# A change to a kernel

A Trainium2 kernel in raw Bass. Each change is traced through the code before it is run; then its result is given, and at the end why.

## The inputs

From the reference program:

~~~python
D_MODEL = 1024
BATCH = 1
SEQ = 512
DEPTH = 1
DEC_BATCH = 1
DEC_SEQ = 256
PAST_LEN = 128
SSM_EXPAND = 2
D_INNER = SSM_EXPAND * D_MODEL
SSM_HEAD_DIM = 64
SSM_HEADS = D_INNER // SSM_HEAD_DIM
SSM_GROUPS = 8
HEADS_PER_GROUP = SSM_HEADS // SSM_GROUPS
D_STATE = 128
CONV_K = 5
CHUNK = 128
CONV_CH = D_INNER + 2 * SSM_GROUPS * D_STATE
DT_MIN = 1e-3
DT_MAX = 1e-1
POOL_WIDTH = D_MODEL
POOL_WINDOWS = (2, 4, 8, 16)
POOL_GROUPS = len(POOL_WINDOWS)
POOL_GROUP_DIM = POOL_WIDTH // POOL_GROUPS
N_EXPERTS = 16
CAPACITY_FACTOR = 2
EXPERT_FF = 2816
EPS = 1e-6
IN_COLS = D_INNER + CONV_CH + 2 * SSM_HEADS + POOL_WIDTH + 2 * D_MODEL
kernel_name = "hybrid_ssd_pool_ec_encoder"
~~~

The reference program's inputs, by name, type and shape:

~~~text
x_prompt: float32 [1, 512, 1024]
x_sample: float32 [1, 256, 1024]
norm_mix_w: float32 [1, 1024]
w_in: float32 [1, 1024, 9280]
conv_w: float32 [1, 5, 4096]
conv_b: float32 [1, 4096]
dt_bias_f: float32 [1, 32]
dt_bias_b: float32 [1, 32]
a_log_f: float32 [1, 32]
a_log_b: float32 [1, 32]
d_skip: float32 [1, 32]
ssm_norm_w: float32 [1, 2048]
w_ssm_out: float32 [1, 2048, 1024]
w_pool: float32 [1, 4, 256, 256]
pool_scale: float32 [1, 1024]
w_o: float32 [1, 1024, 1024]
norm_ffn_w: float32 [1, 1024]
w_router: float32 [1, 1024, 16]
w_gate: float32 [1, 16, 1024, 2816]
w_up: float32 [1, 16, 1024, 2816]
w_down: float32 [1, 16, 2816, 1024]
norm_final_w: float32 [1024]
~~~

## The kernel

This version passes the check below. Parts that the changes do not touch are left out, as marked.

~~~python
from contextlib import ExitStack
import concourse.bass as bass
from concourse import mybir
F32 = mybir.dt.float32
F32R = mybir.dt.float32r
I32 = mybir.dt.int32
ALU = mybir.AluOpType
ACT = mybir.ActivationFunctionType
AX_X = mybir.AxisListType.X
P = 128
D = 1024
KD = D // P
SEQS = (512, 256)
T = sum(SEQS)
NT = T // P
NTP = SEQS[0] // P
G = 8
H = 4
HD = 64
GW = H * HD
NH = 2 * G * H
# ... lines 22 to 27 stand in the diff
POOL_IN = PB + SEQS[0] + 2 * PB + SEQS[1] + PB
E = 16
CAPS = tuple(2 * s // E for s in SEQS)
SLOTS = sum(CAPS)
FT = 2816 // P
UNITS = (2,) * 5 + (1,) + (2,) * 5 + (1,)
NU = len(UNITS)
RAW = 3
UT = max(UNITS)
UW = UT * P * (2 * KD + KD)
# ... lines 38 to 43 stand in the diff
BWD_STATE = {2: 0, 1: 1, 0: 2, 4: 3}
def chunk_col(c):
    return c * P + (4 if c >= NTP else 0)
def heads(ap):
    return ap.rearrange("p (h w) -> p h w", h=H)
def per_head(ap):
    return ap.unsqueeze(2).to_broadcast([P, H, HD])
class Steps:
    def __init__(self, eng, sem, base=0):
        self.eng, self.sem, self.base, self.n = eng, sem, base, 0
    def __call__(self, ins):
        ins.then_inc(self.sem, 1)
        self.n += 1
        self.eng.wait_ge(self.sem, self.base + self.n)
class Alloc:
    def __init__(self, nc, ctx):
        self.nc, self.ctx = nc, ctx
    def sb(self, name, shape, dt=F32):
        return self.ctx.enter_context(self.nc.sbuf_tensor(name, shape, dt))
    def ps(self, name, shape):
        return self.ctx.enter_context(self.nc.psum_tensor(name, shape, F32))
    def sem(self, name):
        return self.ctx.enter_context(self.nc.semaphore(name))
    def sems(self, *names):
        return [self.sem(n) for n in names]
def prepare(nc, A, cst, hT, head_tab, acs):
    with ExitStack() as ctx:
        a = Alloc(nc, ctx)
        ident, tri_f, tri_b, ones, neg_half = cst
# ... lines 73 to 80 left out
        bias = a.sb("bias", [P, NH])
# ... lines 82 to 93 left out
        m_x, m_xT, m_small, m_const, m_acs = a.sems("m_x", "m_xT", "m_small", "m_const", "m_acs")
        s_ssq, s_rstd, s_diag, s_bc, s_hT = a.sems("s_ssq", "s_rstd", "s_diag", "s_bc", "s_hT")
        s_dt, s_dve, s_act, s_cum, s_cumT, s_copy = a.sems("s_dt", "s_dve", "s_act", "s_cum", "s_cumT", "s_copy")
        s_neg, s_absv, s_ones, s_dA, s_de = a.sems("s_neg", "s_absv", "s_ones", "s_dA", "s_de")
# ... lines 98 to 124 left out
        def _(act):
# ... lines 126 to 139 left out
            act.activation(e[:], e[:], ACT.Exp).then_inc(s_act, 1)
            for d, src in enumerate((p_bc, p_T)):
                act.wait_ge(s_cumT, d + 1)
                act.activation(acT[:, d].rearrange("r c l -> r (c l)"), src[0:G * H, 0:T], ACT.Copy).then_inc(s_copy, 1)
            act.wait_ge(s_de, 1)
            act.activation(v[:], v[:], ACT.Exp).then_inc(s_act, 1)
            act.activation(z[:], acum[:], ACT.Exp).then_inc(s_act, 1)
            act.activation(q[:], tot[:], ACT.Exp).then_inc(s_act, 1)
        @block.tensor
        def _(pe):
# ... lines 150 to 153 left out
            mm.then_inc(s_bc, 1)
            pe.wait_ge(s_hT, KD)
            pe.wait_ge(m_small, 16)
            for c in range(NT):
                for k in range(KD):
                    mm = pe.matmul(cum(p_dt)[:, c, :], hT[:, k, c * P:(c + 1) * P], wdt[:, k, :],
                                   start=(k == 0), stop=(k == KD - 1))
            mm.then_inc(s_dt, 1)
            pe.wait_ge(s_dA, 3)
            for c in range(NT):
                for t, w in ((p_f, tri_f), (p_b, tri_b), (p_tot, ones)):
                    mm = pe.matmul(cum(t)[:, c, :], w[:], dA[:, c, :], start=True, stop=True)
            mm.then_inc(s_cum, 1)
            for d, (t, w) in enumerate(((p_bc, tri_f), (p_T, tri_b))):
                for c in range(NT):
                    mm = pe.matmul(t[0:G * H, c * P:(c + 1) * P], dAd[:, d, c, :], w[:],
                                   start=True, stop=True)
                mm.then_inc(s_cumT, 1)
        @block.vector
        def _(dve):
            dve.wait_ge(m_const, 96)
            dve.wait_ge(s_rstd, 2)
            for c in range(NT):
                ins = dve.tensor_scalar(diag[:, c, :], ident[:], rstd[:, c:c + 1], None, ALU.mult)
            ins.then_inc(s_diag, 1)
            dve.wait_ge(m_xT, 16)
            dve.wait_ge(s_bc, 1)
            for k in range(KD):
                dve.scalar_tensor_tensor(out=hT[:, k, :], in0=xT[:, k, :], scalar=nmix[:, k:k + 1],
                                         in1=p_bc[:, 0:T], op0=ALU.mult, op1=ALU.mult).then_inc(s_hT, 1)
# ... lines 184 to 211 left out
            dve.tensor_tensor(v[:], tot[:], acum[:], ALU.subtract).then_inc(s_de, 1)
            dve.tensor_copy(head_tab[:, :, ACUM], by_group(acum[:]))
# ... lines 214 to 218 left out
            dve.tensor_copy(head_tab[:, :, DC], by_group(q[:]))
def mixer(nc, A, cst, hT, head_tab, acs, ys):
    with ExitStack() as ctx:
# ... lines 222 to 234 stand in the diff
        xtok = a.sb("xtok", [P, NT, GW])
        btok = a.sb("btok", [P, NT, P])
        cbm = a.sb("cbm", [P, NT, 2, P])
        xdt = a.sb("xdt", [P, NT, 2, GW])
# ... lines 239 to 246 stand in the diff
        sqj = a.sb("sqj", [P, GW])
        ssq = a.sb("ssqg", [P, NT])
        rstd = a.sb("rstdg", [P, NT])
        yt = a.sb("yt", [P, 2, T])
        pp = [a.ps(f"pp{i}", [P, 1024]) for i in range(2)]
# ... lines 252 to 263 stand in the diff
        s_tr, s_xb, s_cbm, s_ct, s_xdt = a.sems("s_tr", "s_xb", "s_cbm", "s_ct", "s_xdt")
        s_ust, s_stm, s_st = a.sems("s_ust", "s_stm", "s_st")
        s_seg, s_exp, s_m, s_y = a.sems("s_seg", "s_exp", "s_m", "s_y")
        s_ycs, s_yc, s_yz = a.sems("s_ycs", "s_yc", "s_yz")
        s_sq, s_rs, s_yn, s_yt, s_yte = a.sems("s_sq", "s_rs", "s_yn", "s_yt", "s_yte")
        def is0(g):
            return isinstance(g, int) and g == 0
        block = ctx.enter_context(nc.Block())
# ... lines 272 to 278 stand in the diff
            with sp.Fori(1, G) as g:
                for j in range(4):
                    sp.wait_ge(s_proj, 6 * g + (j - 5))
                    sp.dma_start(wx[:, j], A["w_x"][g, j]).then_inc(s_wx[j], 16)
                sp.wait_ge(s_proj, 6 * g)
                sp.dma_start(wz[:], A["w_z"][g]).then_inc(s_wz, 16)
# ... lines 285 to 298 stand in the diff
                pool.sem_inc(s_go, 1)
                for lo, hi in ((0, NTP), (NTP, NT)):
                    col = chunk_col(lo)
                    ins = pool.tensor_copy(ct[:, lo:hi, :].rearrange("p c n -> p (c n)"),
                                           u[:, 3, col:col + (hi - lo) * P])
                ins.then_inc(s_ct, 1)
# ... lines 305 to 320 stand in the diff
                rs = Steps(pool, s_rs, 2 * gs)
                rs(pool.tensor_scalar(ssq[:], ssq[:], 1.0 / GW, EPS, ALU.mult, ALU.add))
                rs(pool.tensor_tensor(rstd[:], ssq[:], neg_half[:], ALU.pow))
            pool.memset(pad[:], 0.0).then_inc(s_zero, 1)
            ssd(0)
            with pool.Fori(1, G) as gs:
                ssd(gs)
        @block.scalar
# ... lines 329 to 338 stand in the diff
                    act.wait_ge(s_u, 4 * g + (j - 1))
                act.activation(th[:, j % 2, :], u[:, j, :], ACT.Tanh).then_inc(s_tanh, 1)
            def tanh_z(g, j):
# ... lines 342 to 361 stand in the diff
                    act.wait_ge(s_rs, 2 * gs)
# ... lines 363 to 472 stand in the diff
                    pe.matmul(poff[:, 0, :], ct[:, c, :], st[:, FWD_STATE[c], 0, :], start=True, stop=True)
                if c in BWD_STATE:
                    pe.matmul(poff[:, 1, :], ct[:, c, :], st[:, BWD_STATE[c], 1, :], start=True, stop=True)
# ... lines 476 to 520 stand in the diff
                if j == 0 and not is0(g):
                    dve.wait_ge(s_tr, 6 * g)
                    dve.wait_ge(s_ct, g)
# ... lines 524 to 533 stand in the diff
                        tap(ins)
                ins.then_inc(s_conv, 1)
            def silu(g, j):
                dve.wait_ge(s_tanh, 4 * g + (j + 1))
                dve.wait_ge(s_conv, 4 * g + (j + 1))
                dve.scalar_tensor_tensor(out=u[:, j, :], in0=th[:, j % 2, :], scalar=1.0, in1=u[:, j, :],
                                         op0=ALU.add, op1=ALU.mult).then_inc(s_u, 1)
            def gate(g, j):
                lo, hi = (0, NTP) if j == 4 else (NTP, NT)
                dve.wait_ge(s_zt, 2 * g + (j - 3))
                flat = zs[:, lo:hi, :].rearrange("p c w -> p (c w)")
                dve.scalar_tensor_tensor(out=flat, in0=flat, scalar=1.0, in1=pp[j % 2][:, 0:(hi - lo) * GW],
                                         op0=ALU.add, op1=ALU.mult).then_inc(s_zs, 1)
            def conv_params(g):
                if not is0(g):
                    dve.wait_ge(s_conv, 4 * g)
                dve.tensor_scalar(conv_par[:].unsqueeze(1), conv_tab[:, bass.ds(g, 1), :], 0.5, None, ALU.mult)\
                   .then_inc(s_cpar, 1)
                dve.wait_ge(s_cpar, g + 1)
# ... lines 553 to 601 stand in the diff
                dve.wait_ge(s_xdt, 6 * gs + (c + 1))
                dirs = [d for d, have in enumerate((FWD_STATE, BWD_STATE)) if c in have]
                for d in dirs:
                    ins = dve.tensor_tensor(heads(off[:, d, :]), heads(poff[:, d, :]),
# ... lines 606 to 612 stand in the diff
                dve.wait_ge(s_yc, 6 * gs + (c + 1))
                dve.wait_ge(s_zs, 2 * gs + 2)
                dve.scalar_tensor_tensor(out=y[:, c, :], in0=y[:, c, :], scalar=0.5, in1=zs[:, c, :],
                                         op0=ALU.mult, op1=ALU.mult).then_inc(s_yz, 1)
            def normed(gs):
                dve.wait_ge(s_rs, 2 * gs + 2)
                dve.wait_ge(s_yz, 6 * gs + NT)
                for c in range(NT):
# ... lines 621 to 670 stand in the diff
            for j in range(4):
                conv(0, j)
                silu(0, j)
            gate(0, 4)
            gate(0, 5)
            both(1, 0)
            with dve.Fori(2, G) as g:
                both(g, g - 1)
            both(None, G - 1)
def merge(nc, A, hT, ys, mT):
    with ExitStack() as ctx:
        a = Alloc(nc, ctx)
        yT = a.sb("yT", [P, G, 2, T])
        wg = a.sb("wg", [P, 6, KD, P])
# ... lines 685 to 690 stand in the diff
        pooled = a.sb("pooled", [P, 2, T])
        ya = a.sb("ya", [P, 2, T])
        ta = a.sb("ta", [P, 2, T])
# ... lines 694 to 700 stand in the diff
        s_mm, s_ev, s_zero, s_win, s_pool, s_half, s_out, s_mg = a.sems(
            "q_mm", "q_ev", "q_zero", "q_win", "q_pool", "q_half", "q_out", "q_mg")
        U, YA, GA, MX, GB = range(5)
        steps = sum(len(WINDOWS[:q + 1]) for q in range(NQ))
        block = ctx.enter_context(nc.Block())
# ... lines 706 to 711 stand in the diff
                        order = (U, GA, GB)[j // 2]
                        sp.wait_ge(s_mm, 10 * (q - 1) + 2 * order + j % 2 + 1)
                    sp.dma_start(wg[:, j], A["w_g"][q, j]).then_inc(s_wg[j], 16)
                    if j == 1:
# ... lines 716 to 719 left out
                        if q == 0:
                            sp.dma_start(yT[:], ys.rearrange("g p i t -> p g i t")).then_inc(m_y, 16)
# ... lines 722 to 726 left out
                        sp.dma_start(icnt[:], A["icnt"][q].partition_broadcast(P)).then_inc(m_ic, 16)
        @block.tensor
        def _(pe):
            n = 0
            def product(lhs, rhs, count):
# ... lines 732 to 734 left out
                for n0, n1 in ((0, SEQS[0]), (SEQS[0], T)):
                    for k in range(count):
                        mm = pe.matmul(pq[n % 4][:, n0:n1], lhs(k), rhs(k)[:, n0:n1],
                                       start=(k == 0), stop=(k == count - 1))
                mm.then_inc(s_mm, 1)
                n += 1
            for q in range(NQ):
# ... lines 742 to 748 stand in the diff
                for i in range(2):
                    pe.wait_ge(s_wg[2 + i], 16 * (q + 1))
                    product(lambda k: wg[:, 2 + i, k, :], lambda k: hT[:, k, :], KD)
# ... lines 752 to 759 left out
        def _(act):
# ... lines 761 to 763 left out
            for q in range(NQ):
                for kind in range(5):
# ... lines 766 to 769 left out
                    for i in range(2):
                        act.wait_ge(s_mm, n + 1)
                        src = pq[n % 4]
                        if kind == U:
                            act.activation(up[:, i, PB:PB + SEQS[0]], src[:, 0:SEQS[0]], ACT.Copy)
                            ins = act.activation(up[:, i, 3 * PB + SEQS[0]:3 * PB + T], src[:, SEQS[0]:T], ACT.Copy)
                        elif kind == YA:
                            ins = act.activation(ya[:, i, :], src[:, 0:T], ACT.Copy)
                        elif kind == MX:
                            ins = act.activation(mx[:, i, :], src[:, 0:T], ACT.Copy,
                                                 scale=pscale[:, 2 * q + i:2 * q + i + 1])
                        else:
                            dst = ta if kind == GA else tb
                            ins = act.activation(dst[:, i, :], src[:, 0:T], ACT.Tanh, scale=0.5)
                        ins.then_inc(s_ev, 1)
                        n += 1
        @block.gpsimd
        def _(pool):
            pool.memset(up[:], 0.0).then_inc(s_zero, 1)
            done = 0
            for q in range(NQ):
# ... lines 791 to 794 left out
                for s in range(q + 1):
# ... lines 796 to 800 left out
                    pool.tensor_tensor(dst[:, :, 0:length], src[:, :, 0:length], src[:, :, shift:shift + length],
                                       ALU.add).then_inc(s_win, 1)
                    done += 1
                    src = dst
        @block.vector
# ... lines 806 to 811 stand in the diff
                dve.wait_ge(s_win, done)
                dve.wait_ge(s_ev, 10 * q + 2)
                dve.wait_ge(m_ic, 16 * (q + 1))
# ... lines 815 to 817 left out
                parts = ((0, SEQS[0], PB), (SEQS[0], T, 3 * PB))
                for lo, hi, border in parts:
                    n = hi - lo
                    ins = dve.tensor_tensor(pooled[:, :, lo:hi], src[:, :, lo + border - half:lo + border - half + n],
                                            icnt[:, lo:hi].unsqueeze(1).to_broadcast([P, 2, n]), ALU.mult)
                ins.then_inc(s_out, 1)
                chained += 1
                dve.wait_ge(s_out, chained)
                for lo, hi, border in parts:
                    ins = dve.tensor_tensor(pooled[:, :, lo:hi], pooled[:, :, lo:hi],
                                            up[:, :, lo + border:hi + border], ALU.subtract)
                ins.then_inc(s_pool, 1)
                dve.wait_ge(s_ev, 10 * q + 2 * GA + 2)
                ins = dve.scalar_tensor_tensor(out=ya[:], in0=ta[:], scalar=1.0, in1=ya[:], op0=ALU.add, op1=ALU.mult)
                ins.then_inc(s_out, 1)
                dve.wait_ge(s_ev, 10 * q + 2 * GB + 2)
                ins = dve.scalar_tensor_tensor(out=mx[:], in0=tb[:], scalar=1.0, in1=mx[:], op0=ALU.add, op1=ALU.mult)
                ins.then_inc(s_out, 1)
                chained += 2
                dve.wait_ge(s_out, chained)
                dve.scalar_tensor_tensor(out=mT[:, 2 * q:2 * q + 2, :], in0=ya[:], scalar=0.5, in1=mx[:],
                                         op0=ALU.mult, op1=ALU.add).then_inc(s_mg, 1)
def router(nc, A, cst, mT, h2, xa, idx, aff):
    with ExitStack() as ctx:
        a = Alloc(nc, ctx)
        ident, tri_f, tri_b, ones, neg_half = cst
# ... lines 844 to 856 left out
        ROWS = 32 + E
# ... lines 858 to 873 left out
        m_c, s_st, r_wo = a.sems("m_c", "r_st", "r_wo")
        s_x = a.sems("r_x0", "r_x1")
        s_xa = a.sems("r_xa0", "r_xa1")
        s_h2 = a.sems("r_h20", "r_h21")
        s_o, s_x2, s_sq, s_rs, s_h, s_t, s_ht, s_l, s_pr, s_mx, s_e = a.sems(
            "r_o", "r_x2", "r_sq", "r_rs", "r_h", "r_t", "r_ht", "r_l", "r_pr", "r_mx", "r_e")
        s_c, s_pb, s_pt, s_ch, s_pos, s_posT, s_oh, s_ia, s_init = a.sems(
# ... lines 881 to 1054 left out
        ident = cst[0]
# ... lines 1056 to 1086 left out
        turned = p_x[:].rearrange("p (k s) -> p k s", k=KD)[:, :, 0:SLOTS]
# ... lines 1088 to 1223 left out
            def turn(e, u):
                n = NU * e + u
                pe.wait_ge(s_hid, n + 3)
                pe.wait_ge(s_hl, n + 1)
                for i in range(UNITS[u]):
                    mm = pe.transpose(p_h[u % 2][:, i * SLOTS:(i + 1) * SLOTS], hid[:, u % 2, i * P:(i + 1) * P],
                                      ident[0:SLOTS, 0:SLOTS])
                mm.then_inc(s_t, 1)
# ... lines 1232 to 1314 left out
    ys = nc.dram_tensor("ys", (G, P, 2, T), F32).ap()
# ... lines 1316 to 1319 left out
        cst = [a.sb(n, [P, P]) for n in ("ident", "tri_f", "tri_b", "ones")] + [a.sb("neg_half", [P, NT])]
# ... lines 1321 to 1324 left out
            hT = m.sb("hT", [P, KD, T])
# ... lines 1326 to 1334 left out
def kernel(**inputs):
# ... lines 1336 to 1359 left out
    nw = w["ssm_norm_w"][0].reshape(G, 2, P).transpose(2, 0, 1)
    skip = np.broadcast_to(w["d_skip"][0].reshape(1, G, H), (P, G, H))
    gate = w["w_gate"][0].reshape(E, KD, P, FT, P)
# ... lines 1363 to 1376 left out
    for win in WINDOWS:
        for s in SEQS:
            pos = np.arange(s)
            n = np.clip(pos + win - win // 2, 0, s) - np.clip(pos - win // 2, 0, s)
            counts.append(1.0 / n)
    arrays = {
        "x": x.reshape(NT, P, D),
        "xT": x.T.reshape(KD, P, T).transpose(1, 0, 2),
        "norm_mix": w["norm_mix_w"][0].reshape(KD, P).T,
        "w_dt": dtw.transpose(0, 1, 3, 2, 4).reshape(P, KD, NH),
        "dt_bias": by_head(w["dt_bias_f"][0], w["dt_bias_b"][0]),
        "a_log": by_head(w["a_log_f"][0], w["a_log_b"][0]),
# ... lines 1389 to 1395 stand in the diff
        "pool_scale": w["pool_scale"][0].reshape(KD, P).T,
        "w_o": w["w_o"][0].reshape(KD, P, D).transpose(1, 0, 2),
        "norm_ffn": w["norm_ffn_w"][0],
        "w_router": w["w_router"][0].reshape(KD, P, E).transpose(1, 0, 2),
        "w_e": w_e,
        "norm_final": w["norm_final_w"],
        "ident": np.eye(P, dtype=np.float32),
        "tri_f": tri.T,
# ... lines 1404 to 1410 left out
    A = {k[3:]: nc.dram_tensor(k, v.shape, _mybir.dt.from_np(v.dtype), kind="ExternalInput").ap()
         for k, v in arrays.items()}
# ... lines 1413 to 1416 left out
~~~

## The check

Each version is built for the chip and then run in the instruction-level simulator with its race detector on. The run must end, and the outputs must be finite and agree with the reference within bounds. A version can fail by a data race, a semaphore race, a deadlock, NaN or inf, wrong values, a read of memory that it has not written, or a refusal by the build. The simulator fills memory that was never written with NaN and refuses most reads of bytes that still belong to an earlier tile.

## Change 1, to the kernel above

~~~diff
--- before.py
+++ after.py
@@ -22,6 +22,7 @@
 TAPS = 5
 CONV_IN = 2 + SEQS[0] + 4 + SEQS[1] + 2
 CONV_OUT = CONV_IN - (TAPS - 1)
+PARTS = 4 * 3 + NT
 NQ = 4
 WINDOWS = (2, 4, 8, 16)
 PB = 8
@@ -38,6 +39,7 @@
 EPS = 1e-6
 ACUM, DT, DTDE, DS, DC = range(5)
 LOG_TERMS = 9
+DEC = 3
 STATE_STEPS = ((0, 3), (1, 2), (2, 1), (4, 5))
 STATE_FROM = (None, 0, 1, None)
 FWD_STATE = {1: 0, 2: 1, 3: 2, 5: 3}
@@ -222,13 +224,13 @@
         a = Alloc(nc, ctx)
         ident, tri_f, tri_b, ones, neg_half = cst
         conv_tab = a.sb("conv_tab", [P, G, 4 * (TAPS + 1)])
-        out_tab = a.sb("out_tab", [P, G, 2 + H])
+        skip_tab = a.sb("skip_tab", [P, G, H])
         conv_par = a.sb("conv_par", [P, 4 * (TAPS + 1)])
-        out_par = a.sb("out_par", [P, 2 + H])
+        skip = a.sb("skip", [P, H])
         head_par = a.sb("head_par", [P, 5, NT, 2 * H])
         wx = a.sb("wx", [P, 4, KD, P])
         wz = a.sb("wz", [P, KD, GW])
-        pad = a.sb("pad", [P, 4, CONV_IN])
+        pad = a.sb("pad", [P, 2, CONV_IN])
         u = a.sb("u", [P, 4, CONV_OUT])
         th = a.sb("th", [P, 2, CONV_OUT])
         ct = a.sb("ct", [P, NT, P])
@@ -239,8 +241,7 @@
         xw = a.sb("xw", [P, NT, 2, GW])
         st = a.sb("st", [P, len(STATE_STEPS), 2, GW])
         stt = a.sb("stt", [P, 2, GW])
-        bc = a.sb("bc", [P, 2, 2, H, P])
-        dec = a.sb("dec", [P, 2, 2, H, P])
+        dec = a.sb("dec", [P, DEC, 2, H, P])
         zs = a.sb("zs", [P, NT, GW])
         y = a.sb("y", [P, NT, GW])
         off = a.sb("off", [P, 2, GW])
@@ -252,12 +253,12 @@
         ptr = a.ps("ptr", [P, 3, P])
         pst = a.ps("pst", [P, 2, GW])
         poff = a.ps("poff", [P, 2, GW])
-        pdy = a.ps("pdy", [P, 2 * GW])
-        pdg, pyt = pdy[:, 0:GW], pdy[:, GW:2 * GW]
-        pcb = pdy[:, 0:P]
+        pdg = a.ps("pdg", [P, GW])
+        pyt = pst[:, 0, :]
+        pcb = (pdg[:, 0:P], poff[:, 0, 0:P])
         m_par, s_wz, s_ysp = a.sems("m_par", "s_wz", "s_ysp")
         s_wx = a.sems(*[f"s_wx{j}" for j in range(4)])
-        s_bc = a.sems("s_bc0", "s_bc1")
+        s_bc = a.sems(*[f"s_bc{i}" for i in range(DEC)])
         s_zero, s_go, s_hpar, s_cpar = a.sems("s_zero", "s_go", "s_hpar", "s_cpar")
         s_proj, s_pad, s_tap, s_conv, s_tanh, s_u = a.sems("s_proj", "s_pad", "s_tap", "s_conv", "s_tanh", "s_u")
         s_zt, s_zs = a.sems("s_zt", "s_zs")
@@ -272,7 +273,7 @@
         @block.sync
         def _(sp):
             sp.dma_start(conv_tab[:], A["conv_tab"]).then_inc(m_par, 16)
-            sp.dma_start(out_tab[:], A["out_tab"]).then_inc(m_par, 16)
+            sp.dma_start(skip_tab[:], A["d_skip"]).then_inc(m_par, 16)
             for j in range(4):
                 sp.dma_start(wx[:, j], A["w_x"][0, j]).then_inc(s_wx[j], 16)
             sp.dma_start(wz[:], A["w_z"][0]).then_inc(s_wz, 16)
@@ -285,14 +286,14 @@
         @block.gpsimd
         def _(pool):
             def load_bc(gs, c):
-                if not (is0(gs) and c < 2):
-                    pool.wait_ge(s_seg, 6 * gs + (c - 1))
-                pool.dma_start(bc[:, c % 2].rearrange("p d h l -> p (d h) l"),
+                if not (is0(gs) and c < DEC):
+                    pool.wait_ge(s_y, 6 * gs + (c - DEC + 1))
+                pool.dma_start(dec[:, c % DEC].rearrange("p d h l -> p (d h) l"),
                                acs[bass.ds(gs * 2 * H, 2 * H), c * P:(c + 1) * P].partition_broadcast(P))\
-                    .then_inc(s_bc[c % 2], 16)
+                    .then_inc(s_bc[c % DEC], 16)
             def ssd(gs):
-                load_bc(gs, 0)
-                load_bc(gs, 1)
+                for c in range(DEC):
+                    load_bc(gs, c)
                 pool.wait_ge(s_u, 4 * gs + 4)
                 if not is0(gs):
                     pool.wait_ge(s_y, 6 * gs)
@@ -305,16 +306,17 @@
                 pool.wait_ge(s_hpar, gs + 1)
                 if not is0(gs):
                     pool.wait_ge(s_ust, 4 * gs)
-                    pool.wait_ge(s_yt, 6 * gs)
                 for c in range(NT):
                     pool.wait_ge(s_xb, 6 * gs + (c + 1))
                     for d in range(2):
                         for dst, kind in ((xdt, DT), (xw, DTDE)):
                             pool.tensor_tensor(heads(dst[:, c, d, :]), heads(xtok[:, c, :]),
                                                per_head(head_par[:, kind, c, d * H:(d + 1) * H]), ALU.mult)
-                    pool.tensor_tensor(heads(y[:, c, :]), heads(xtok[:, c, :]), per_head(out_par[:, 2:2 + H]),
+                    if not is0(gs):
+                        pool.wait_ge(s_yt, 6 * gs + (c - 5))
+                    pool.tensor_tensor(heads(y[:, c, :]), heads(xtok[:, c, :]), per_head(skip[:]),
                                        ALU.mult).then_inc(s_xdt, 1)
-                for c in range(2, NT):
+                for c in range(DEC, NT):
                     load_bc(gs, c)
                 pool.wait_ge(s_sq, 6 * gs + NT)
                 pool.sem_inc(s_go, 1)
@@ -329,10 +331,11 @@
         def _(act):
             def to_pad(g, j):
                 act.wait_ge(s_proj, 6 * g + (j + 1))
-                if not is0(g):
-                    act.wait_ge(s_conv, 4 * g + (j - 3))
-                act.activation(pad[:, j, 2:2 + SEQS[0]], pp[j % 2][:, 0:SEQS[0]], ACT.Copy)
-                act.activation(pad[:, j, 6 + SEQS[0]:6 + T], pp[j % 2][:, SEQS[0]:T], ACT.Copy).then_inc(s_pad, 1)
+                if not (is0(g) and j < 2):
+                    act.wait_ge(s_conv, 4 * g + (j - 1))
+                act.activation(pad[:, j % 2, 2:2 + SEQS[0]], pp[j % 2][:, 0:SEQS[0]], ACT.Copy)
+                act.activation(pad[:, j % 2, 6 + SEQS[0]:6 + T], pp[j % 2][:, SEQS[0]:T], ACT.Copy)\
+                   .then_inc(s_pad, 1)
             def tanh_conv(g, j):
                 act.wait_ge(s_conv, 4 * g + (j + 1))
                 if not (is0(g) and j < 2):
@@ -342,20 +345,27 @@
                 lo, hi = (0, NTP) if j == 4 else (NTP, NT)
                 act.wait_ge(s_proj, 6 * g + (j + 1))
                 if not is0(g):
-                    act.wait_ge(s_yz, 6 * g)
+                    act.wait_ge(s_yz, 6 * g + (hi - NT))
                 act.activation(zs[:, lo:hi, :].rearrange("p c w -> p (c w)"), pp[j % 2][:, 0:(hi - lo) * GW],
                                ACT.Tanh, scale=0.5).then_inc(s_zt, 1)
-            def rows(gs):
-                if not is0(gs):
+            def rows(gs, c):
+                if c == 0 and not is0(gs):
                     act.wait_ge(s_xdt, 6 * gs)
                     act.wait_ge(s_ust, 4 * gs)
-                for c in range(NT):
-                    act.wait_ge(s_tr, 6 * gs + (c + 1))
-                    act.activation(xtok[:, c, :], ptr[:, 0:2, :].rearrange("p a b -> p (a b)"), ACT.Copy)
-                    act.activation(btok[:, c, :], ptr[:, 2, :], ACT.Copy).then_inc(s_xb, 1)
+                act.wait_ge(s_tr, 6 * gs + (c + 1))
+                act.activation(xtok[:, c, :], ptr[:, 0:2, :].rearrange("p a b -> p (a b)"), ACT.Copy)
+                act.activation(btok[:, c, :], ptr[:, 2, :], ACT.Copy).then_inc(s_xb, 1)
             def decay(gs, c):
+                act.wait_ge(s_bc[c % DEC], 16 * NT // DEC * gs + 16 * (c // DEC + 1))
+                act.wait_ge(s_hpar, gs + 1)
+                for d in range(2):
+                    for h in range(H):
+                        x = d * H + h
+                        ins = act.activation(dec[:, c % DEC, d, h, :], dec[:, c % DEC, d, h, :], ACT.Relu,
+                                             scale=-1.0, bias=head_par[:, ACUM, c, x:x + 1])
+                ins.then_inc(s_seg, 1)
                 act.wait_ge(s_seg, 6 * gs + (c + 1))
-                act.activation(dec[:, c % 2], dec[:, c % 2], ACT.Exp).then_inc(s_exp, 1)
+                act.activation(dec[:, c % DEC], dec[:, c % DEC], ACT.Exp, scale=-1.0).then_inc(s_exp, 1)
             def square(gs, c):
                 act.wait_ge(s_yz, 6 * gs + (c + 1))
                 if c == 0 and not is0(gs):
@@ -363,110 +373,122 @@
                 if not (is0(gs) and c == 0):
                     act.wait_ge(s_sq, 6 * gs + c)
                 act.activation(sqj[:], y[:, c, :], ACT.Square, accum_out=ssq[:, c:c + 1]).then_inc(s_sq, 1)
-            def y_out(gs):
-                act.wait_ge(s_hpar, gs + 1)
-                if not is0(gs):
-                    act.wait_ge(s_ysp, 16 * gs)
-                for c in range(NT):
-                    act.wait_ge(s_yt, 6 * gs + (c + 1))
-                    for i in range(2):
-                        ins = act.activation(yt[:, i, c * P:(c + 1) * P], pyt[:, i * P:(i + 1) * P], ACT.Copy,
-                                             scale=out_par[:, i:i + 1])
-                    ins.then_inc(s_yte, 1)
-                act.wait_ge(s_yte, 6 * gs + NT)
-                act.dma_start(ys[gs], yt[:]).then_inc(s_ysp, 16)
-            def both(g, gs):
-                rows(gs)
+            def y_out(gy, c):
+                if c == 0 and not is0(gy):
+                    act.wait_ge(s_ysp, 16 * gy)
+                act.wait_ge(s_yt, 6 * gy + (c + 1))
+                act.activation(yt[:, :, c * P:(c + 1) * P], pyt.rearrange("p (i n) -> p i n", i=2), ACT.Copy)\
+                   .then_inc(s_yte, 1)
+                if c == NT - 1:
+                    act.wait_ge(s_yte, 6 * gy + NT)
+                    act.dma_start(ys[bass.ds(gy, 1)].rearrange("o p i t -> p (o i) t"), yt[:]).then_inc(s_ysp, 16)
+            def both(g, gs, gy):
+                def turned(c):
+                    if gy is not None:
+                        y_out(gy, c)
+                    rows(gs, c)
+                def ahead(step, j):
+                    if g is not None:
+                        step(g, j)
+                turned(0)
+                turned(1)
                 decay(gs, 0)
+                turned(2)
+                ahead(to_pad, 0)
+                turned(3)
                 decay(gs, 1)
-                if g is not None:
-                    to_pad(g, 0)
-                    tanh_conv(g, 0)
-                    to_pad(g, 1)
+                turned(4)
+                ahead(tanh_conv, 0)
+                turned(5)
+                ahead(to_pad, 1)
+                decay(gs, 2)
+                ahead(tanh_conv, 1)
+                ahead(to_pad, 2)
+                ahead(tanh_conv, 2)
+                decay(gs, 3)
                 square(gs, 0)
-                decay(gs, 2)
-                if g is not None:
-                    tanh_conv(g, 1)
+                decay(gs, 4)
+                ahead(to_pad, 3)
                 square(gs, 1)
-                decay(gs, 3)
-                if g is not None:
-                    to_pad(g, 2)
+                ahead(tanh_conv, 3)
+                decay(gs, 5)
                 square(gs, 2)
-                decay(gs, 4)
-                if g is not None:
-                    tanh_conv(g, 2)
                 square(gs, 3)
-                decay(gs, 5)
-                if g is not None:
-                    to_pad(g, 3)
+                ahead(tanh_z, 4)
                 square(gs, 4)
-                if g is not None:
-                    tanh_conv(g, 3)
                 square(gs, 5)
-                if g is not None:
-                    tanh_z(g, 4)
-                y_out(gs)
-                if g is not None:
-                    tanh_z(g, 5)
+                ahead(tanh_z, 5)
             act.wait_ge(s_zero, 1)
             for j in range(4):
                 to_pad(0, j)
                 tanh_conv(0, j)
             tanh_z(0, 4)
             tanh_z(0, 5)
-            both(1, 0)
+            both(1, 0, None)
             with act.Fori(2, G) as g:
-                both(g, g - 1)
-            both(None, G - 1)
+                both(g, g - 1, g - 2)
+            both(None, G - 1, G - 2)
+            for c in range(NT):
+                y_out(G - 1, c)
             act.wait_ge(s_ysp, 16 * G)
         @block.tensor
         def _(pe):
-            def project(g, j):
-                if j >= 2:
-                    pe.wait_ge(s_pad, 4 * g + (j - 1))
-                elif not is0(g):
-                    pe.wait_ge(s_zs, 2 * g + (j - 1))
+            def project(g, n):
+                j, part = divmod(n, 3) if n < 12 else ((4, n - 12) if n < 16 else (5, n - 16))
+                last = part == (2, 2, 2, 2, 3, 1)[j]
+                if part == 0:
+                    if j >= 2:
+                        pe.wait_ge(s_pad, 4 * g + (j - 1))
+                    elif not is0(g):
+                        pe.wait_ge(s_zs, 2 * g + (j - 1))
+                    if j < 4:
+                        pe.wait_ge(s_wx[j], 16 * g + 16)
+                    else:
+                        pe.wait_ge(s_wz, 16 * g + 16)
                 if j < 4:
-                    pe.wait_ge(s_wx[j], 16 * g + 16)
-                    for n0, n1 in ((0, SEQS[0]), (SEQS[0], T)):
-                        for k in range(KD):
-                            mm = pe.matmul(pp[j % 2][:, n0:n1], wx[:, j, k, :], hT[:, k, n0:n1],
-                                           start=(k == 0), stop=(k == KD - 1))
+                    n0, n1 = (SEQS[0], T) if last else (0, SEQS[0])
+                    ks = range(KD) if last else range(part * KD // 2, (part + 1) * KD // 2)
+                    for k in ks:
+                        mm = pe.matmul(pp[j % 2][:, n0:n1], wx[:, j, k, :], hT[:, k, n0:n1],
+                                       start=(k == 0), stop=(k == KD - 1))
                 else:
-                    pe.wait_ge(s_wz, 16 * g + 16)
-                    lo, hi = (0, NTP) if j == 4 else (NTP, NT)
-                    for c in range(lo, hi):
-                        for k in range(KD):
-                            mm = pe.matmul(pp[j % 2][:, (c - lo) * GW:(c - lo + 1) * GW],
-                                           hT[:, k, c * P:(c + 1) * P], wz[:, k, :],
-                                           start=(k == 0), stop=(k == KD - 1))
-                mm.then_inc(s_proj, 1)
-            def turn(gs):
-                pe.wait_ge(s_u, 4 * gs + 4)
-                for c in range(NT):
-                    if not (is0(gs) and c == 0):
-                        pe.wait_ge(s_xb, 6 * gs + c)
-                        pe.wait_ge(s_cbm, 6 * gs + c)
-                    col = chunk_col(c)
-                    for j in range(3):
-                        pe.transpose(ptr[:, j, :], u[:, j, col:col + P], ident[:])
-                    if c == 0 and not is0(gs):
+                    c = part + (0 if j == 4 else NTP)
+                    for k in range(KD):
+                        mm = pe.matmul(pp[j % 2][:, part * GW:(part + 1) * GW],
+                                       hT[:, k, c * P:(c + 1) * P], wz[:, k, :],
+                                       start=(k == 0), stop=(k == KD - 1))
+                if last:
+                    mm.then_inc(s_proj, 1)
+            def turn(gs, c):
+                if c == 0:
+                    pe.wait_ge(s_u, 4 * gs + 4)
+                    if not is0(gs):
+                        pe.wait_ge(s_yc, 6 * gs)
+                if not (is0(gs) and c == 0):
+                    pe.wait_ge(s_xb, 6 * gs + c)
+                if not (is0(gs) and c < 2):
+                    pe.wait_ge(s_cbm, 6 * gs + (c - 1))
+                col = chunk_col(c)
+                for j in range(3):
+                    pe.transpose(ptr[:, j, :], u[:, j, col:col + P], ident[:])
+                pe.matmul(pcb[c % 2], u[:, 2, col:col + P], u[:, 3, col:col + P], start=True, stop=True)\
+                  .then_inc(s_tr, 1)
+            def states(gs, k):
+                if k == 0:
+                    pe.wait_ge(s_xdt, 6 * gs + NT)
+                    pe.wait_ge(s_xb, 6 * gs + NT)
+                    if not is0(gs):
                         pe.wait_ge(s_yte, 6 * gs)
-                    pe.matmul(pcb, u[:, 2, col:col + P], u[:, 3, col:col + P], start=True, stop=True)\
-                      .then_inc(s_tr, 1)
-            def states(gs):
-                pe.wait_ge(s_xdt, 6 * gs + NT)
-                pe.wait_ge(s_xb, 6 * gs + NT)
-                for k, chunks in enumerate(STATE_STEPS):
-                    if not (is0(gs) and k == 0):
-                        pe.wait_ge(s_st, 4 * gs + k)
-                    for d, c in enumerate(chunks):
-                        mm = pe.matmul(pst[:, d, :], btok[:, c, :], xw[:, c, d, :], start=True, stop=True)
-                    mm.then_inc(s_ust, 1)
+                if not (is0(gs) and k == 0):
+                    pe.wait_ge(s_st, 4 * gs + k)
+                for d, c in enumerate(STATE_STEPS[k]):
+                    mm = pe.matmul(pst[:, d, :], btok[:, c, :], xw[:, c, d, :], start=True, stop=True)
+                mm.then_inc(s_ust, 1)
             def output(gs, c):
                 if c == 0:
                     pe.wait_ge(s_ct, gs + 1)
                     pe.wait_ge(s_st, 4 * gs + 4)
+                    pe.wait_ge(s_cbm, 6 * gs + NT)
                 if not (is0(gs) and c == 0):
                     pe.wait_ge(s_yc, 6 * gs + c)
                 if c in FWD_STATE:
@@ -476,45 +498,37 @@
                 pe.wait_ge(s_m, 6 * gs + (c + 1))
                 for h in range(H):
                     for d in range(2):
-                        mm = pe.matmul(pdg[:, h * HD:(h + 1) * HD], dec[:, c % 2, d, h, :],
+                        mm = pe.matmul(pdg[:, h * HD:(h + 1) * HD], dec[:, c % DEC, d, h, :],
                                        xdt[:, c, d, h * HD:(h + 1) * HD], start=(d == 0), stop=(d == 1))
                 mm.then_inc(s_y, 1)
-            def turn_y(gs):
-                pe.wait_ge(s_yn, gs + 1)
+            def turn_y(gy, c):
+                if c == 0:
+                    pe.wait_ge(s_yn, gy + 1)
+                    pe.wait_ge(s_st, 4 * gy + 4)
+                if not (is0(gy) and c == 0):
+                    pe.wait_ge(s_yte, 6 * gy + c)
+                for i in range(2):
+                    mm = pe.transpose(pyt[:, i * P:(i + 1) * P], y[:, c, i * P:(i + 1) * P], ident[:])
+                mm.then_inc(s_yt, 1)
+            def both(g, gs, gy):
+                steps = []
                 for c in range(NT):
-                    if not (is0(gs) and c == 0):
-                        pe.wait_ge(s_yte, 6 * gs + c)
-                    for i in range(2):
-                        mm = pe.transpose(pyt[:, i * P:(i + 1) * P], y[:, c, i * P:(i + 1) * P], ident[:])
-                    mm.then_inc(s_yt, 1)
-            def both(g, gs):
-                turn(gs)
-                if g is not None:
-                    project(g, 0)
-                states(gs)
-                if g is not None:
-                    project(g, 1)
-                output(gs, 0)
-                output(gs, 1)
-                if g is not None:
-                    project(g, 2)
-                output(gs, 2)
-                output(gs, 3)
-                if g is not None:
-                    project(g, 3)
-                output(gs, 4)
-                output(gs, 5)
-                if g is not None:
-                    project(g, 4)
-                turn_y(gs)
-                if g is not None:
-                    project(g, 5)
-            for j in range(6):
-                project(0, j)
-            both(1, 0)
+                    steps.append([(turn, gs, c)] if gy is None else [(turn_y, gy, c), (turn, gs, c)])
+                steps += [[(states, gs, k)] for k in range(len(STATE_STEPS))]
+                steps += [[(output, gs, c)] for c in range(NT)]
+                for n in range(PARTS):
+                    for step, group, m in steps[n] if n < len(steps) else ():
+                        step(group, m)
+                    if g is not None:
+                        project(g, n)
+            for n in range(PARTS):
+                project(0, n)
+            both(1, 0, None)
             with pe.Fori(2, G) as g:
-                both(g, g - 1)
-            both(None, G - 1)
+                both(g, g - 1, g - 2)
+            both(None, G - 1, G - 2)
+            for c in range(NT):
+                turn_y(G - 1, c)
         @block.vector
         def _(dve):
             def conv(g, j):
@@ -524,10 +538,10 @@
                 dve.wait_ge(s_pad, 4 * g + (j + 1))
                 w0 = j * (TAPS + 1)
                 tap = Steps(dve, s_tap, (TAPS - 1) * (4 * g + j))
-                tap(dve.tensor_scalar(u[:, j, :], pad[:, j, 0:CONV_OUT], conv_par[:, w0:w0 + 1],
+                tap(dve.tensor_scalar(u[:, j, :], pad[:, j % 2, 0:CONV_OUT], conv_par[:, w0:w0 + 1],
                                       conv_par[:, w0 + TAPS:w0 + TAPS + 1], ALU.mult, ALU.add))
                 for k in range(1, TAPS):
-                    ins = dve.scalar_tensor_tensor(out=u[:, j, :], in0=pad[:, j, k:k + CONV_OUT],
+                    ins = dve.scalar_tensor_tensor(out=u[:, j, :], in0=pad[:, j % 2, k:k + CONV_OUT],
                                                    scalar=conv_par[:, w0 + k:w0 + k + 1], in1=u[:, j, :],
                                                    op0=ALU.mult, op1=ALU.add)
                     if k < TAPS - 1:
@@ -553,49 +567,39 @@
             def head_params(gs):
                 if not is0(gs):
                     dve.wait_ge(s_xdt, 6 * gs)
-                    dve.wait_ge(s_yte, 6 * gs)
-                dve.tensor_copy(out_par[:].unsqueeze(1), out_tab[:, bass.ds(gs, 1), :])
+                    dve.wait_ge(s_exp, 6 * gs)
+                dve.tensor_copy(skip[:].unsqueeze(1), skip_tab[:, bass.ds(gs, 1), :])
                 dve.tensor_copy(head_par[:].rearrange("p k c x -> p (k c x)").unsqueeze(1),
                                 head_tab[:].rearrange("p g k c x -> p g (k c x)")[:, bass.ds(gs, 1), :])\
                    .then_inc(s_hpar, 1)
                 dve.wait_ge(s_hpar, gs + 1)
-            def masked_cb(gs):
-                for c in range(NT):
-                    dve.wait_ge(s_tr, 6 * gs + (c + 1))
-                    dve.tensor_tensor(cbm[:, c, 0, :], pcb, tri_f[:], ALU.mult)
-                    dve.tensor_tensor(cbm[:, c, 1, :], pcb, tri_b[:], ALU.mult).then_inc(s_cbm, 1)
-            def seg(gs, c):
-                dve.wait_ge(s_bc[c % 2], 48 * gs + 16 * (c // 2 + 1))
-                if not (is0(gs) and c < 2):
-                    dve.wait_ge(s_y, 6 * gs + (c - 1))
-                for d in range(2):
-                    for h in range(H):
-                        ins = dve.tensor_scalar(dec[:, c % 2, d, h, :], bc[:, c % 2, d, h, :],
-                                                head_par[:, ACUM, c, d * H + h:d * H + h + 1], 0.0,
-                                                ALU.subtract, ALU.min)
-                ins.then_inc(s_seg, 1)
+            def masked_cb(gs, c):
+                dve.wait_ge(s_tr, 6 * gs + (c + 1))
+                if c == 0 and not is0(gs):
+                    dve.wait_ge(s_m, 6 * gs)
+                dve.tensor_tensor(cbm[:, c, 0, :], pcb[c % 2], tri_f[:], ALU.mult)
+                dve.tensor_tensor(cbm[:, c, 1, :], pcb[c % 2], tri_b[:], ALU.mult).then_inc(s_cbm, 1)
             def decayed(gs, c):
                 dve.wait_ge(s_exp, 6 * gs + (c + 1))
                 dve.wait_ge(s_cbm, 6 * gs + (c + 1))
                 for d in range(2):
-                    ins = dve.tensor_tensor(dec[:, c % 2, d], dec[:, c % 2, d],
+                    ins = dve.tensor_tensor(dec[:, c % DEC, d], dec[:, c % DEC, d],
                                             cbm[:, c, d, :].unsqueeze(1).to_broadcast([P, H, P]), ALU.mult)
                 ins.then_inc(s_m, 1)
-            def carry(gs):
-                if not is0(gs):
+            def carry(gs, k):
+                if k == 0 and not is0(gs):
                     dve.wait_ge(s_y, 6 * gs)
-                for k, chunks in enumerate(STATE_STEPS):
-                    dve.wait_ge(s_ust, 4 * gs + (k + 1))
-                    if STATE_FROM[k] is None:
-                        dve.tensor_copy(st[:, k], pst[:]).then_inc(s_st, 1)
-                        continue
-                    dve.wait_ge(s_st, 4 * gs + k)
-                    for d, c in enumerate(chunks):
-                        ins = dve.tensor_tensor(heads(stt[:, d, :]), heads(st[:, STATE_FROM[k], d, :]),
-                                                per_head(head_par[:, DC, c, d * H:(d + 1) * H]), ALU.mult)
-                    ins.then_inc(s_stm, 1)
-                    dve.wait_ge(s_stm, 2 * gs + k)
-                    dve.tensor_tensor(st[:, k], stt[:], pst[:], ALU.add).then_inc(s_st, 1)
+                dve.wait_ge(s_ust, 4 * gs + (k + 1))
+                if STATE_FROM[k] is None:
+                    dve.tensor_copy(st[:, k], pst[:]).then_inc(s_st, 1)
+                    return
+                dve.wait_ge(s_st, 4 * gs + k)
+                for d, c in enumerate(STATE_STEPS[k]):
+                    ins = dve.tensor_tensor(heads(stt[:, d, :]), heads(st[:, STATE_FROM[k], d, :]),
+                                            per_head(head_par[:, DC, c, d * H:(d + 1) * H]), ALU.mult)
+                ins.then_inc(s_stm, 1)
+                dve.wait_ge(s_stm, 2 * gs + k)
+                dve.tensor_tensor(st[:, k], stt[:], pst[:], ALU.add).then_inc(s_st, 1)
             N_YCS = sum(2 + (c in FWD_STATE) + (c in BWD_STATE) - 1 for c in range(NT))
             def combine(gs, c, ycs):
                 dve.wait_ge(s_y, 6 * gs + (c + 1))
@@ -606,7 +610,7 @@
                                             per_head(head_par[:, DS, c, d * H:(d + 1) * H]), ALU.mult)
                 ins.then_inc(s_ycs, 1)
                 ycs.n += 1
-                ycs(dve.tensor_tensor(y[:, c, :], y[:, c, :], pdg, ALU.add))
+                ycs(dve.tensor_tensor(y[:, c, :], y[:, c, :], pdg[:], ALU.add))
                 for d in dirs[:-1]:
                     ycs(dve.tensor_tensor(y[:, c, :], y[:, c, :], off[:, d, :], ALU.add))
                 dve.tensor_tensor(y[:, c, :], y[:, c, :], off[:, dirs[-1], :], ALU.add).then_inc(s_yc, 1)
@@ -621,50 +625,46 @@
                     ins = dve.tensor_scalar(y[:, c, :], y[:, c, :], rstd[:, c:c + 1], None, ALU.mult)
                 ins.then_inc(s_yn, 1)
             def both(g, gs):
+                ycs = Steps(dve, s_ycs, N_YCS * gs)
+                def ahead(step, j):
+                    if g is not None:
+                        step(g, j)
                 if g is not None:
                     conv_params(g)
                 head_params(gs)
-                ycs = Steps(dve, s_ycs, N_YCS * gs)
-                masked_cb(gs)
-                seg(gs, 0)
-                seg(gs, 1)
-                if g is not None:
-                    conv(g, 0)
-                carry(gs)
+                masked_cb(gs, 0)
+                masked_cb(gs, 1)
+                masked_cb(gs, 2)
+                ahead(conv, 0)
+                masked_cb(gs, 3)
+                masked_cb(gs, 4)
+                ahead(silu, 0)
+                masked_cb(gs, 5)
+                ahead(conv, 1)
                 decayed(gs, 0)
-                if g is not None:
-                    silu(g, 0)
+                carry(gs, 0)
+                ahead(silu, 1)
                 decayed(gs, 1)
+                carry(gs, 1)
+                decayed(gs, 2)
+                carry(gs, 2)
+                ahead(conv, 2)
+                carry(gs, 3)
+                ahead(silu, 2)
                 combine(gs, 0, ycs)
-                seg(gs, 2)
-                if g is not None:
-                    conv(g, 1)
+                decayed(gs, 3)
                 combine(gs, 1, ycs)
-                seg(gs, 3)
-                decayed(gs, 2)
-                if g is not None:
-                    silu(g, 1)
-                decayed(gs, 3)
+                ahead(conv, 3)
+                decayed(gs, 4)
                 combine(gs, 2, ycs)
-                seg(gs, 4)
-                if g is not None:
-                    conv(g, 2)
+                ahead(silu, 3)
+                decayed(gs, 5)
                 combine(gs, 3, ycs)
-                seg(gs, 5)
-                decayed(gs, 4)
-                if g is not None:
-                    silu(g, 2)
-                decayed(gs, 5)
+                ahead(gate, 4)
                 combine(gs, 4, ycs)
-                if g is not None:
-                    conv(g, 3)
                 combine(gs, 5, ycs)
-                if g is not None:
-                    silu(g, 3)
-                    gate(g, 4)
+                ahead(gate, 5)
                 normed(gs)
-                if g is not None:
-                    gate(g, 5)
                 assert ycs.n == N_YCS
             dve.wait_ge(m_par, 32)
             conv_params(0)
@@ -685,6 +685,7 @@
         ws = a.sb("ws", [P, 2, 2 * G, P])
         wpl = a.sb("wpl", [P, 2, 2 * P])
         pscale = a.sb("pscale", [P, KD])
+        nw = a.sb("nw", [P, 2 * G])
         icnt = a.sb("icnt", [P, T])
         up = a.sb("up", [P, 2, POOL_IN])
         win = [a.sb(f"win{i}", [P, 2, POOL_IN]) for i in range(2)]
@@ -694,7 +695,7 @@
         mx = a.sb("mx", [P, 2, T])
         tb = a.sb("tb", [P, 2, T])
         pq = [a.ps(f"pq{i}", [P, 1024]) for i in range(4)]
-        m_y, m_ps, m_ic = a.sems("m_y", "m_ps", "m_ic")
+        m_y, m_ps, m_ic, m_nw, s_yn = a.sems("m_y", "m_ps", "m_ic", "m_nw", "q_yn")
         s_wg = a.sems(*[f"s_wg{j}" for j in range(6)])
         s_ws = a.sems("s_ws0", "s_ws1")
         s_wp = a.sem("s_wp")
@@ -706,6 +707,7 @@
         @block.sync
         def _(sp):
             sp.dma_start(pscale[:], A["pool_scale"]).then_inc(m_ps, 16)
+            sp.dma_start(nw[:], A["ssm_norm"]).then_inc(m_nw, 16)
             for q in range(NQ):
                 for j in range(6):
                     if q:
@@ -742,7 +744,7 @@
                 for i in range(2):
                     pe.wait_ge(s_wg[i], 16 * (q + 1))
                     product(lambda k: wg[:, i, k, :], lambda k: hT[:, k, :], KD)
-                pe.wait_ge(m_y, 16)
+                pe.wait_ge(s_yn, 2 * G)
                 for i in range(2):
                     pe.wait_ge(s_ws[i], 16 * (q + 1))
                     product(lambda k: ws[:, i, k, :], lambda k: yT[:, k // 2, k % 2, :], 2 * G)
@@ -806,6 +808,11 @@
         def _(dve):
             dve.wait_ge(m_ps, 16)
             dve.tensor_scalar(pscale[:], pscale[:], 0.5, None, ALU.mult).then_inc(s_half, 1)
+            dve.wait_ge(m_nw, 16)
+            dve.wait_ge(m_y, 16)
+            for i in range(2 * G):
+                dve.tensor_scalar(yT[:, i // 2, i % 2, :], yT[:, i // 2, i % 2, :], nw[:, i:i + 1], None, ALU.mult)\
+                   .then_inc(s_yn, 1)
             done = chained = merged = 0
             for q in range(NQ):
                 done += q + 1
@@ -1389,7 +1396,8 @@
         "w_x": np.concatenate([xs, b, c], axis=3).transpose(2, 3, 0, 1, 4),
         "w_z": z.transpose(2, 0, 1, 3),
         "conv_tab": conv_tab,
-        "out_tab": np.concatenate([nw, skip], axis=2),
+        "d_skip": skip,
+        "ssm_norm": nw.reshape(P, 2 * G),
         "w_g": np.concatenate(pool_in, axis=3).transpose(2, 3, 0, 1, 4),
         "w_s": w["w_ssm_out"][0].reshape(2 * G, P, KD, P).transpose(2, 1, 0, 3),
         "w_p": w["w_pool"][0].reshape(NQ, 2, P, 2 * P).transpose(0, 2, 1, 3),
~~~

### Trace

1. Hunks in order.
 - Constants: `PARTS = 4 * 3 + NT` = 18, `DEC = 3`.
 - SBUF: `out_tab`/`out_par` become `skip_tab`/`skip`; `pad` goes from 4 slots to 2; `bc` is removed; `dec` goes from 2 slots to 3.
 - PSUM: `pdy` is removed; `pdg` is its own tensor, `pyt` is `pst[:, 0, :]`, and `pcb` is a pair in `pdg` and `poff`. There are three `s_bc` semaphores.
 - Sync: loads `skip_tab`.
 - Pool: the broadcast lands in `dec` directly, gated by `s_y`; the `s_yt` wait moves per chunk.
 - ACT: `to_pad` uses `j % 2`; `rows` is per chunk; `decay` gains a Relu pass; `y_out` runs one group later.
 - PE: `project` is cut into 18 parts; `turn` and `turn_y` are per chunk, `states` is per step; `turn_y` is one group late.
 - DVE: `conv` reads `pad[:, j % 2]`; `seg` is removed; `masked_cb` and `carry` are per step; `both` is reordered.
 - Merge: `nw`, `m_nw` and `s_yn`, with 16 scalings of `yT`. Host: arrays `d_skip` and `ssm_norm`.

2. Space and banks. `bc` took 2·2·4·128·4 = 8192 bytes per partition, `dec` grows by 4096, and `pad` shrinks by half, so mixer SBUF falls. Merge gains 64 bytes. PSUM: `pp` takes 4 banks, and `ptr`, `pst`, `poff` and `pdg` take one each: 8, as before.

3. Does three-slot `dec` get overwritten too soon? The load for chunk c waits `s_y >= 6*gs + (c - 2)`, which counts the output three chunks back. For gs=0, c=3 that is 1, so `output(0, 0)` is complete. For gs=1, c=0 it is 4, so chunk 3 of group 0 is complete. The ACT wait is `16 * NT // DEC * gs + 16 * (c // DEC + 1)` = 32·gs + 16 or 32. Each slot gets two loads per group, so the full counts agree and only one load per slot is in flight.

4. Is the decay formula the same? Relu(−bc + ACUM) is max(ACUM − bc, 0), and Exp with scale −1 gives exp(min(bc − ACUM, 0)), the old value. The second pass waits on `s_seg`, incremented by the last Relu. The bias is a [128,1] SBUF operand, which ScalarE takes. `head_params` waits `s_exp, 6 * gs` before it rewrites `head_par`, and `s_xdt` before it rewrites `skip`.

5. `pyt` in the bank of `pst`. `turn_y(gy, 0)` waits `s_st, 4 * gy + 4`, so DVE has finished that group's `pst` reads. `states(gs, 0)` waits `s_yte, 6 * gs`, so ACT has drained group gs−1. Within `turn_y`, `s_yte, 6 * gy + c` keeps PE off the bank while ACT reads it.

6. `pcb` in the banks of `pdg` and `poff`. `turn(gs, 0)` waits `s_yc, 6 * gs` for the previous group's combines. Turn c waits `s_cbm, 6 * gs + (c - 1)`, which says the reader of chunk c−2, the same bank, is done. Chunk c−1 is read from the other bank. `output(gs, 0)` waits `s_cbm, 6 * gs + NT`. No collision is seen, but PE needs DVE's `masked_cb` progress in order to finish its turns, so the DVE order has to be laid against it.

7. `pad` with two slots. `to_pad(0, 2)` waits `s_conv >= 1`, the conv that read slot 0. `to_pad(1, 0)` waits `s_conv >= 3`, which covers conv(0, 2), the last reader of slot 0. The memset covers both slots, and the two copies leave the border columns zero.

8. Run the first `both(1, 0)` on DVE. Printed order: `conv_params(1)`, `head_params(0)`, `masked_cb(0, 0)`, `(0, 1)`, `(0, 2)`, `ahead(conv, 0)`, and only then `masked_cb(gs, 3)`. After the first three, `s_cbm` is 3. `ahead(conv, 0)` calls `conv(1, 0)`, whose unchanged head reads `if j == 0 and not is0(g):` / `dve.wait_ge(s_tr, 6 * g)` / `dve.wait_ge(s_ct, g)`. With g=1 the wait is `s_tr >= 6`, protecting `u` of group 0 from being overwritten before all six turns have read it.

9. Can `s_tr` reach 6 while DVE stands there? Only `turn` increments it, once per chunk.
 - turn(0, 0) and turn(0, 1): no `s_cbm` wait.
 - turn(0, 2): needs 1. turn(0, 3): needs 2. turn(0, 4): needs 3. All are met by the three `masked_cb` calls.
 - turn(0, 5): needs `6 * 0 + (5 - 1)` = 4.
 `s_cbm` stays at 3, because the fourth increment is in `masked_cb(0, 3)`, behind `conv(1, 0)` in the DVE stream. `s_tr` stops at 5. DVE waits for 6 and PE waits for `s_cbm` 4: a closed cycle.

10. Could another stream break it? `s_cbm` is incremented only in `masked_cb` and `s_tr` only in `turn`. VectorE's queue is strict FIFO, so nothing behind the wait gets out. On PE the matmuls after the `s_cbm` wait sit behind it too. The old order called all of `masked_cb(gs)` before `conv(g, 0)`, so there all six turns could finish first. Every group with a `conv(g, 0)` ahead has the same arithmetic: 6gs+6 wanted against 6gs+5 reachable.

11. Does execution reach that point? The prologue projects group 0 in 18 parts. `divmod(n, 3)` gives j = 0..3, then four parts for j=4 and two for j=5; `last` picks parts 2, 2, 2, 2, 3, 1, so `s_proj` gets 6 increments. Conv, silu and gates for group 0 follow. In `both(1, 0, None)` ACT does `rows(0, 0)`, `rows(0, 1)`, `decay(0, 0)` and `rows(0, 2)`. `to_pad(1, 0)` needs `s_proj >= 7`: project(1, 0..2) sits after turns 0, 1 and 2 on PE, so it arrives. `decay(0, 1)` needs `s_bc` and `s_hpar`, both met. Pool has `s_u >= 4`, so `s_ct` reaches 1. The two engines arrive at their waits.

12. Remaining places. `pool.wait_ge(s_yt, 6 * gs + (c - 5))` counts the transposition of chunk c of group gs−1, the last reader of `y[:, c]`. The zs wait `6 * g + (hi - NT)` covers chunks below `hi`. In merge, PE waits `s_yn, 2 * G` = 16, the number of scalings, and those wait for `m_nw` and `m_y`. The store view `"o p i t -> p (o i) t"` merges an axis of size 1; whether the builder accepts that is not shown in the printed lines. It is a small risk of refusal only.

13. Weighing. Steps 3 to 7 and 12 leave no race or value fault. Steps 8 to 10 give a cycle independent of timing: DVE in `conv(1, 0)` wants `s_tr` 6, and PE in `turn(0, 5)` wants `s_cbm` 4. It would be met in the first steady pass, before any output is written. The forecast is a deadlock.

Verdict before the run: it deadlocks (chance of passing: 3 in 100).

### Result

The version deadlocked.

~~~text
DeadlockException: Deadlock detected!
simulate(): machine quiescent with 47 timeline(s) still parked — deadlock:
  core 0 I-1272: parked on SemWait { wait: SyncWait { sync_type: semaphore, id: 145, ant_name: Some("s_cbm"), wait_mode: sem_ge_imm, wait_value: Some(4), wait_reg: None }, receive_overhead_ns: 29 }
  core 0 I-2036: parked on SemWait { wait: SyncWait { sync_type: semaphore, id: 143, ant_name: Some("s_tr"), wait_mode: sem_ge_imm, wait_value: Some(6), wait_reg: None }, receive_overhead_ns: 11 }
  core 0 I-380: parked on SemWait { wait: SyncWait { sync_type: semaphore, id: 144, ant_name: Some("s_xb"), wait_mode: sem_ge_imm, wait_value: Some(6), wait_reg: None }, receive_overhead_ns: 35 }
[cut]
~~~

## Trying a fix

Steps 8 to 10 found it: `s_cbm` 4 is PE's wait in `turn(0, 5)`, `s_tr` 6 is DVE's in `conv(1, 0)`; the message is cut. The same slip hides later: `gate(1, 4)` needs `project(1, 15)`, queued behind `output(0, 5)`, which needs `combine(0, 4)`. Both calls must move.

~~~diff
--- before.py
+++ after.py
@@ -636,6 +636,6 @@
                 masked_cb(gs, 1)
                 masked_cb(gs, 2)
+                masked_cb(gs, 3)
                 ahead(conv, 0)
-                masked_cb(gs, 3)
                 masked_cb(gs, 4)
                 ahead(silu, 0)
@@ -661,6 +661,6 @@
                 decayed(gs, 5)
                 combine(gs, 3, ycs)
+                combine(gs, 4, ycs)
                 ahead(gate, 4)
-                combine(gs, 4, ycs)
                 combine(gs, 5, ycs)
                 ahead(gate, 5)
~~~

With `masked_cb(gs, 3)` first, `s_cbm` reaches 4, the sixth turn runs and `conv` gets `s_tr` 6. With `combine(gs, 4, ycs)` first, `s_yc` reaches 5, `output(gs, 5)` and `project(g, 15)` run, and `tanh_z` releases the gate. No count or buffer changes, and all waits stay. The other cross-engine orders trace through to the end. A race in the parts no run has reached, or in left-out lines, is the remaining risk. Chance of passing: 87 in 100.

The patched version passed the check.

The run confirms that the two moves together let the simulation end with right values; it did not test either hunk alone, and the patched version was not run on a chip. The patch cures both orders. "Both calls must move" is too strong for the gate: PE could issue `project(g, 15)` before `output(gs, 5)`.

## Why change 1 failed

The rule comes from the code: each engine's stream is in order, and a semaphore wait stops what follows, so every increment that it counts must be reachable without passing it. Before the change the whole `masked_cb(gs)` loop ran ahead of `conv(g, 0)`, and `project(g, 4)` needed no combine that stood behind its gate. The Trainium skill's page on debugging hangs names unsatisfiable waits as a cause of hangs, so a chip would hang as well.

The trace in hindsight. The forecast was right, by the real cause. Steps 8 to 10 decided it, and they hold: the wanted values stand in the message, the reached values 3 and 5 come from the count. The walk never laid the later DVE order against PE, so it missed the cycle of `gate(1, 4)`, which the try found from the code; no run stopped there. Step 12's doubt about the view `"o p i t -> p (o i) t"` is settled: the version was built and simulated. The clearances of steps 3 to 7 are consistent with the pass of the patched version, which keeps those waits.

To carry over. When loops on several engines are cut into per-chunk steps and interleaved, take each wait, whatever count it asks for, and follow the increments it needs through all the streams to check that none of them stands behind that same wait; after finding one cycle, lay the rest of the order out too.
